# A change to a kernel

A Trainium2 kernel in raw Bass. Each change is traced through the code before it is run; then its result is given, and at the end why.

## The inputs

From the reference program:

~~~python
D_MODEL = 1024
BATCH = 1
SEQ = 256
DEPTH = 2
GRID_W = 64
CTX_LEN = 256
BLOCK = 128
WINDOW = 128
ROPE_THETA = 10000.0
A_HQ = 8
A_HKV = 2
A_HD = 64
B_H = 4
B_HD = 64
B_VD = 2 * B_HD
C_HQ = 8
C_HKV = 2
C_HD = 128
N_EXPERTS = 16
N_GROUPS = 4
EXPERTS_PER_GROUP = N_EXPERTS // N_GROUPS
TOP_K = 2
D_EXPERT = 512
N_EVEN = (DEPTH + 1) // 2
N_ODD = DEPTH // 2
ALPHA = (2 * DEPTH) ** 0.25
BETA = (8 * DEPTH) ** -0.25
LN_EPS = 1e-5
QK_EPS = 1e-6
SUBLN_EPS = 1e-5
EVEN_SPLITS = (A_HQ * A_HD, A_HKV * A_HD, A_HKV * A_HD, B_H * 2 * B_HD, B_H * 2 * B_HD, B_H * B_VD)
EVEN_IN = sum(EVEN_SPLITS)
EVEN_OUT = A_HQ * A_HD + B_H * B_VD
ODD_SPLITS = (C_HQ * C_HD, C_HKV * C_HD, C_HKV * C_HD)
ODD_IN = sum(ODD_SPLITS)
ODD_OUT = C_HQ * C_HD
DEPTH_2 = 4
N_MIXERS = 3
N_META = 16
NORM_EPS = 1e-6
FOX_HEADS = 16
FOX_HEAD_DIM = D_MODEL // FOX_HEADS
FOX_Q_BLOCK = 128
FOX_IN = 4 * D_MODEL + FOX_HEADS
GLA_HEADS = 4
GLA_DK = D_MODEL // 2 // GLA_HEADS
GLA_GATE_RANK = 16
def setup_inputs(seed=0):
    out = dict(first_inputs(seed))
    for name, value in second_inputs(seed + 1).items():
        if name != "x":
            out[name + "_2"] = value
    return out
def setup_inputs(seed=0):
    import zlib
    import numpy as np
    out = dict(_drawn_inputs(seed))
    spreads = {}
    factors = {'sink_logits': 8.0,
     'lam_k1': 8.0,
     'lam_q2': 5.041,
     'lam_k2': 6.836,
     'subln_g': 5.642,
     'q_norm_g': 8.0,
     'k_norm_g': 8.0,
     'fox_q_gain_2': 8.0,
     'fox_k_gain_2': 8.0,
     'gla_o_gain_2': 4.885,
     'gdn_o_gain_2': 7.314}
    for name, (base, spread) in spreads.items():
        noise = np.random.default_rng([zlib.crc32(name.encode()), seed]).standard_normal(out[name].shape)
        drawn = base * np.exp(spread * noise) if base else spread * noise
        out[name] = jnp.asarray(drawn.astype(out[name].dtype))
    for name, factor in factors.items():
        out[name] = (out[name] * factor).astype(out[name].dtype)
    return out
~~~

## The kernel

This version passes the check below. Parts that the changes do not touch are left out, as marked.

~~~python
from contextlib import ExitStack
import numpy as np
import concourse.bass as bass
from concourse import mybir
F32 = mybir.dt.float32
F32R = mybir.dt.float32r
U32 = mybir.dt.uint32
ACT = mybir.ActivationFunctionType
ALU = mybir.AluOpType
AX_X = mybir.AxisListType.X
P = 128
D = 1024
KC = D // P
SEQ = 256
CTX = 256
T1 = CTX + SEQ
# ... lines 17 to 22 left out
EXPERTS, GROUPS, D_EXPERT = 16, 4, 512
CAPACITY = 128
# ... lines 25 to 30 left out
SLOTS = 6
ROOM = 22048
SPLIT_SLOTS = 3
SLOT = 2048
WIDE = 256
LEVELS = 7
SMALL_COLS = [
    ("cond", KC * 14), ("b_mod", 96), ("ident", 128), ("ln_g", 32), ("ln_b", 32), ("norm_mix", 32), ("norm_ffn", 32),
    ("meta", KC * META), ("w_router", KC * EXPERTS), ("b_router", EXPERTS), ("sink", 8), ("lam", 256),
    ("subln_g", 1), ("qn_g", 1), ("kn_g", 1), ("fox_wf", 2 * KC * 16), ("fox_bf", 32), ("fox_qg", 2), ("fox_kg", 2),
    ("gla_wa", KC * 16), ("gla_w2", 512), ("gla_ba", 4), ("gla_og", 2),
# ... lines 42 to 48 stand in the diff
for _name, _cols in SMALL_COLS:
    SMALL_AT[_name] = (_at, _cols)
    _at += _cols
SMALL = _at
URGENT = SMALL_AT["ln_g"][0]
# ... lines 54 to 61 stand in the diff
    inv = (np.float32(ROPE_THETA) ** (-np.arange(quarter, dtype=np.float32) / np.float32(quarter))).astype(np.float32)
    ang = {0: (n // GRID_W).astype(np.float32)[None, :] * inv[:, None],
           1: (n % GRID_W).astype(np.float32)[None, :] * inv[:, None]}
    cos = np.zeros((P, SEQ), np.float32)
    sin = np.zeros((P, SEQ), np.float32)
# ... lines 67 to 69 left out
        half, q = divmod(r, quarter)
# ... lines 71 to 78 left out
def shape_constants():
# ... lines 80 to 91 left out
    for l in range(LEVELS):
        h = 1 << l
        lv[:, l, :] = ((i[:, None] // (2 * h) == i[None, :] // (2 * h))
                       & (i[:, None] // h % 2 == 0) & (i[None, :] // h % 2 == 1))
    c["levels"] = lv.reshape(P, LEVELS * P)
# ... lines 97 to 103 stand in the diff
    def __init__(self, sem, numbers):
        self.sem, self.numbers, self.n = sem, numbers, 0
    def mark(self, *name):
        self.n += 1
        self.numbers[name] = self.n
        return 1
    def at(self, *name):
        return self.numbers.get(name, 1)
class Core:
    def __init__(self, nc, ctx, dram, values):
        self.nc, self.ctx, self.dram, self.values = nc, ctx, dram, values
# ... lines 115 to 121 left out
        with ExitStack() as scope:
            self.ACC = scope.enter_context(nc.sbuf_tensor("ACC", [P, KC, T1], F32))
        self.ACC_part = ctx.enter_context(nc.sbuf_tensor("ACC_part", [P, KC, T1], F32R))
        self.MOD = self.sbuf("MOD", [P, 96, 2])
        self.small = self.sbuf("small", [P, SMALL])
        with ExitStack() as scope:
# ... lines 128 to 134 stand in the diff
        with ExitStack() as scope:
            self.room_part = scope.enter_context(nc.sbuf_tensor("room_part", [P, self.room_size], F32R))
# ... lines 137 to 140 left out
        with ExitStack() as scope:
            def split(name, shape):
                return [scope.enter_context(nc.sbuf_tensor(f"{name}_{part}", shape, F32R)) for part in ("hi", "lo")]
            self.HS = split("H_split", [P, KC, T1])
            self.AS = split("A_split", [P, 4, T1])
            scope.enter_context(nc.sbuf_tensor("slot_tokens", [P, 2, D], F32))
            self.AT = [scope.enter_context(nc.sbuf_tensor(f"act_T_{part}", [P, 2, P], F32R)) for part in ("hi", "lo")]
# ... lines 148 to 154 stand in the diff
        self.rs = self.stat[:].rearrange("p a t -> p (a t)")[:, 2 * T2:3 * T2]
        self.rs_rows = self.stat[:].rearrange("p a t -> p (a t)")[:, 3 * T2:3 * T2 + 4]
        self.ps = ctx.enter_context(nc.psum_tensor("ps", [P, 8, 512], F32))
# ... lines 158 to 189 left out
    def sbuf(self, name, shape):
        return self.ctx.enter_context(self.nc.sbuf_tensor(name, shape, F32))
    def count(self, name):
        if name not in self.counts:
            self.counts[name] = Count(self.sem(name), self.values.setdefault(name, {}))
        return self.counts[name]
    def sem(self, name):
        return self.ctx.enter_context(self.nc.semaphore(name))
    def s(self, name, rows=P):
        at, n = SMALL_AT[name]
        return self.small[0:rows, at:at + n]
    def carve(self, sizes, reserve=0):
        at, out = 0, {}
# ... lines 203 to 219 left out
        at = view.offset - self.room[:].offset
# ... lines 221 to 232 left out
    def load(self, sp, g, src):
        if g >= SLOTS:
            sem, count = self.release[g - SLOTS]
# ... lines 236 to 249 left out
class StageCount:
    def __init__(self, count, stage):
        self.count, self.stage = count, stage
    def mark(self, *name):
        return self.count.mark(self.stage, *name)
    def at(self, *name):
        return self.count.at(self.stage, *name)
# ... lines 257 to 260 left out
        kind = type(self).__name__
        self.pe, self.act, self.dve = (StageCount(core.count(f"{kind}_{e}"), core.uid) for e in ("tensor", "scalar", "vector"))
        self.tensor_done, self.scalar_done, self.vector_done = (x.count.sem for x in (self.pe, self.act, self.dve))
# ... lines 264 to 278 left out
class ModSlots:
    PER_LAYER = 6 * D // WIDE
    SIDE, FOUR = 4, 4
    def __init__(self, core, first, n, at=None, banks=(4, 5, 7), turned=6):
        assert n % self.FOUR == 0
        self.c, self.first, self.n, self.banks, self.turned = core, first, n, banks, turned
# ... lines 285 to 290 left out
        self.rows = core.room[:, at:at + 2 * WIDE].rearrange("p (j m) -> p j m", j=2)
        self.pick = core.room[:, at - 2 * self.FOUR:at]
    def sync(self, sp, first=0, last=None):
        for s in range(self.n)[first:last]:
            layer, n = divmod(self.first + s, self.PER_LAYER)
# ... lines 296 to 309 left out
        lo = 2 * (self.FOUR - 1 - j)
# ... lines 311 to 342 left out
        for bank in self.banks:
            dve.memset(c.ps[:, bank, 0:WIDE], 0.0)
        dve.tensor_reduce(self.pick, c.s("ident").rearrange("p (g s) -> p s g", g=self.SIDE)[:, 0:2 * self.FOUR, :], AX_X, ALU.add)\
           .then_inc(c.mod_begun, 1)
    def finish(self, dve, done):
        c = self.c
        dve.wait_ge(c.mod_turned, self.m0 + self.n // self.FOUR)
        lo, hi = 2 * self.first, 2 * (self.first + self.n)
        ps = c.ps[:, self.turned, 0:4 * self.n].rearrange("p (c s) -> p c s", s=2)
# ... lines 352 to 360 left out
        for gate in (16, 40, 64, 88):
# ... lines 362 to 364 left out
                   .then_inc(done.count.sem, done.mark("gate"))
class FirstSlots:
# ... lines 367 to 371 left out
        self.rows = core.room[:, self.ROWS:self.ROWS + 2 * WIDE].rearrange("p (j m) -> p j m", j=2)
        self.pick = core.room[:, 0:self.ROWS]
    def place(self, q, j):
        if q == 0:
            return self.c.ring[:, SLOTS - 2 + j, :]
        at = self.ROWS + 2 * WIDE + (2 * (q - 1) + j) * SLOT
# ... lines 378 to 413 left out
        dve.tensor_reduce(self.pick, c.s("ident").rearrange("p (g s) -> p s g", g=self.SIDE)[:, 0:8, :], AX_X, ALU.add)\
# ... lines 415 to 418 left out
        ps = c.ps[:, self.TURNED, 8 * q:8 * q + 8].rearrange("p (j m s) -> p j m s", j=2, m=2)
# ... lines 420 to 427 left out
class Project(Stage):
# ... lines 429 to 445 left out
        _, kind, lo, n, t0, tn, _ = self.items[i]
        rows, cols = (n, tn) if kind == "feature" else (tn, n)
# ... lines 448 to 453 left out
        for i, (s, kind, lo, n, t0, tn, _) in enumerate(self.items):
# ... lines 455 to 468 left out
    def upper(self, act, s):
        c = self.c
        c.arrived(act, self.g0 + s)
        for half in range(2):
            W = slice(half * SLOT // 2, (half + 1) * SLOT // 2)
# ... lines 474 to 497 left out
    def lower(self, dve, s):
        c = self.c
        hi, lo = self.slot_parts(s)
        for half in range(2):
            W = slice(half * SLOT // 2, (half + 1) * SLOT // 2)
# ... lines 503 to 505 left out
    def vector(self, dve):
        norm, T = self.norm, slice(self.t0, self.t1)
        for k in range(KC):
            dve.wait_ge(self.scalar_done, self.act.at("src", k))
            hi, lo = (p[k][:, T] for p in self.parts)
# ... lines 511 to 525 left out
        return act.activation(dst, ps, ACT.Copy, scale=scale)
# ... lines 527 to 530 left out
def feature_items(dst, slots, t0, tn, scale=1.0, first=0):
# ... lines 532 to 536 left out
def token_items(dst, slots, tiles, lo=0, n=WIDE, at=0):
# ... lines 538 to 550 left out
        at = min(range(len(EPS)), key=lambda j: abs(EPS[j] / QK_EPS - 1.0))
        self.eps = core.s("eps")[:, at:at + 1]
# ... lines 553 to 599 left out
        def add(i):
            x = self.rotated[i]
            dve.wait_ge(self.pooled.sem, self.pooled.at(i))
            dve.wait_ge(self.vector_done, self.dve.at("sin", i))
            dve.tensor_tensor(x, x, self.tmp[:, i % 4, :], ALU.add).then_inc(self.vector_done, self.dve.mark("sum", i))
# ... lines 605 to 630 left out
        self.heads, self.gain, self.sq, self.root, self.column, self.after, self.mods = heads, gain, sq, root, column, after, mods
        at = min(range(len(EPS)), key=lambda j: abs(EPS[j] * after * after / eps - 1.0))
        self.eps = core.s("eps")[:, at:at + 1]
# ... lines 634 to 674 left out
class Attention(Stage):
    def __init__(self, core, items, p, s, pT, cols, mods=None, single=0):
# ... lines 677 to 703 left out
        for half in range(2):
# ... lines 705 to 743 left out
    def tensor(self, pe):
        c, N = self.c, len(self.items)
        ident = c.s("ident")
        for step in range(self.steps_through(3)):
# ... lines 748 to 771 left out
            for i in self.due(step, 2):
                it = self.items[i]
                for m, u in enumerate(self.buffers[i]):
# ... lines 775 to 777 left out
                    for b, (lo, n) in enumerate(self.blocks(it)):
                        tr = pe.transpose(c.ps[0:n, 4 + u, b * P:b * P + it["rows"]],
# ... lines 780 to 937 left out
        for q, at in enumerate((384, 256)):
# ... lines 939 to 958 left out
        ins = dve.tensor_copy(self.causal[:, n:T2], c.s("causal"))
# ... lines 960 to 965 left out
class LayerNorm(Stage):
    MEAN, MEANS, SQUARES, ROOTS = 4, 5, 6, 7
    X_SCALAR = {True: (5, 6, 7), False: (0, 1, 2, 3, 4, 5)}
    def __init__(self, core, layer, streams, nxt, experts, shift_to=None, mods=None):
        super().__init__(core)
        self.prepare(layer, 1, streams, nxt, shift_to)
        self.experts, self.mods = experts, mods
        experts.norm = self
    def sync(self, sp):
# ... lines 975 to 981 stand in the diff
        act.wait_ge(self.experts.sum_done, 1)
    def prepare(self, layer, which, streams, nxt, shift_to):
        c = self.c
        self.layer, self.which, self.streams, self.nxt, self.shift_to = layer, which, streams, nxt, shift_to
# ... lines 986 to 993 left out
    def gate(self, k, st):
        return self.c.mod(self.layer, 2 if self.which == 0 else 5, k, st)
    def x_out(self, k):
        at = self.t0 if self.shift_to is None else self.shift_to
# ... lines 998 to 1000 left out
    def z(self, dve, k, y):
        c = self.c
        for st, s0 in self.streams:
            u = slice(s0, s0 + 256)
            ins = dve.scalar_tensor_tensor(c.ACC[:, k, u], y[:, s0 - self.t0:s0 - self.t0 + 256], self.gate(k, st), c.X[:, k, u],
                                           ALU.mult, ALU.add)
        return ins
# ... lines 1008 to 1069 left out
    def columns_vector(self, dve):
        c = self.c
        if self.nxt:
            layer, part = self.nxt
# ... lines 1074 to 1111 left out
class Router(Stage):
# ... lines 1113 to 1115 left out
        self.behind, self.layer, self.t0, self.tn, self.nt, self.m = behind, layer, t0, tn, tn // P, m
        behind.next = self
        self.cleared = core.count("cleared")
# ... lines 1119 to 1121 left out
    def pool(self, pool):
        pool.wait_ge(self.behind.vector_done, self.behind.dve.at("normed", 0))
        pool.memset(self.c.slot_tokens, 0.0).then_inc(self.cleared.sem, self.cleared.mark(self.layer))
        pool.wait_ge(self.cleared.sem, self.cleared.at(self.layer))
    def tensor(self, pe):
        c, nt, ln = self.c, self.nt, self.behind
        at = SMALL_AT["w_router"][0]
# ... lines 1129 to 1134 left out
        def turn(b):
# ... lines 1136 to 1138 left out
            for k in range(4):
                tr = pe.transpose(c.ps[:, 5 + b % 3, k * P:(k + 1) * P],
                                  c.H[:, 4 * half + k, self.t0 + t * P:self.t0 + (t + 1) * P], c.s("ident"))
            tr.then_inc(self.tensor_done, self.pe.mark("token_rows", b))
# ... lines 1143 to 1151 left out
        both = self.m["b"].rearrange("p t e -> p (t e)")
# ... lines 1153 to 1156 left out
        pe.matmul(c.ps[:, 4, 0:nt * 16], c.s("ones"), both[:, 0:nt * 16], start=True, stop=True)\
          .then_inc(self.tensor_done, self.pe.mark("counts"))
# ... lines 1159 to 1165 stand in the diff
            tr = pe.transpose(c.ps[0:16, 1, t * P:(t + 1) * P], self.m["g"][:, t, :], c.s("ident"))
        tr.then_inc(self.tensor_done, self.pe.mark("turned"))
    def scalar(self, act):
# ... lines 1169 to 1174 left out
        for b in range(2 * self.nt):
# ... lines 1176 to 1179 left out
            if half == 1:
                act.wait_ge(self.scalar_done, self.act.at("token_rows", b))
                act.dma_start(c.dram["tokens"][t * P:(t + 1) * P, :], c.token_rows[:, t, :]).then_inc(c.tokens_stored, 16)
        act.wait_ge(self.tensor_done, self.pe.at("turned"))
        rows = self.m["rows"][0:16, 0:self.tn]
        act.activation(rows, c.ps[0:16, 1, 0:self.tn], ACT.Copy).then_inc(self.scalar_done, self.act.mark("rows"))
        act.wait_ge(self.scalar_done, self.act.at("rows"))
        act.dma_start(c.dram["routes"][:, 0:self.tn], rows).then_inc(c.routes_stored, 16)
    def vector(self, dve):
        c, nt, m = self.c, self.nt, self.m
        n = [0]
        def step(ins):
            ins.then_inc(self.vector_done, self.dve.mark("pick", n[0]))
            dve.wait_ge(self.vector_done, self.dve.at("pick", n[0]))
# ... lines 1194 to 1199 left out
        hi, lo = m["hi"][:, 0:nt * 4, :], m["lo"][:, 0:nt * 4, :]
        dve.tensor_tensor(hi, v[:, :, 0:2], v[:, :, 2:4], ALU.max)
        step(dve.tensor_tensor(lo, v[:, :, 0:2], v[:, :, 2:4], ALU.min))
        gs, g2, g3 = (m["gs"][:, j, 0:nt * 4] for j in range(3))
# ... lines 1204 to 1209 left out
        mx = m["mx"][:, 0:nt]
# ... lines 1211 to 1214 left out
        step(dve.tensor_tensor(g2v, g2v, c.s("group_rank").unsqueeze(1).to_broadcast([P, nt, 4]), ALU.mult))
# ... lines 1216 to 1222 left out
        picked = m["g"][:, 0:nt, :]
        for n_pick in range(2):
            pick = m["pick"][:, n_pick, 0:nt, :]
# ... lines 1226 to 1232 left out
        both = m["b"][:, 0:nt, :]
        picks = [m["pick"][:, j, 0:nt, :] for j in range(2)]
        dve.tensor_tensor(both, picks[0], picks[1], ALU.add).then_inc(self.vector_done, self.dve.mark("member"))
        dve.wait_ge(self.vector_done, self.dve.at("member"))
        step(dve.tensor_tensor(a, both, sc, ALU.mult))
# ... lines 1238 to 1249 stand in the diff
        place = m["place"]
        for j, x in enumerate((a, b)):
            dve.tensor_tensor(x, places, picks[j], ALU.mult).then_inc(self.vector_done, self.dve.mark("places", j))
        for j, x in enumerate((a, b)):
            dve.wait_ge(self.vector_done, self.dve.at("places", j))
            dve.reduce_sum(place[:, j, 0:nt], x, AX_X).then_inc(self.vector_done, self.dve.mark("place", j))
        for t in range(nt):
            for j in range(2):
                dve.wait_ge(self.vector_done, self.dve.at("place", j))
                dve.tensor_scalar(self.m["slots"][:, 2 * t + j, :], c.s("slots"), place[:, j, t:t + 1], None, ALU.is_equal)\
                   .then_inc(self.vector_done, self.dve.mark("slots", t, j))
        dve.wait_ge(self.tensor_done, self.pe.at("counts"))
        step(dve.reduce_sum(m["gs"][:, 0, 0:16], c.ps[:, 4, 0:nt * 16].rearrange("p (t e) -> p e t", e=16), AX_X))
# ... lines 1263 to 1270 stand in the diff
    def __init__(self, core, t0, tn, groups, gate, up, down, gates=0):
        super().__init__(core)
        self.t0, self.tn, self.N = t0, tn, groups
        self.src = {"G": gate, "U": up, "D": down}
# ... lines 1275 to 1306 left out
    def at(v, i, per_round):
        return v if i is None else v + i * per_round
    def load(self, sp, kind, n, i=None):
        c, g = self.c, self.g0 + self.pos(kind, n)
        offset = (lambda size: (n // 2) * size) if i is None else (lambda size: i * size + (n // 2) * size)
        if i is None:
            sem, count = c.release[g - SLOTS]
            sp.wait_ge(sem, count)
        else:
            sp.wait_ge(c.mm_done, i * 24 + (self.through(g - self.g0) - 24))
# ... lines 1317 to 1322 stand in the diff
        def step(n, i=None):
            self.load(sp, "G", n + 1, i)
# ... lines 1325 to 1330 stand in the diff
            step(1, i)
# ... lines 1332 to 1344 left out
        def wide(kind, n, i=None):
# ... lines 1346 to 1386 left out
    def scalar(self, act):
        c, tn = self.c, self.tn
        def upper(kind, n, i=None):
# ... lines 1390 to 1394 left out
            for half in range(2):
                C = slice(half * SLOT // 2, (half + 1) * SLOT // 2)
                act.activation(self.parts(p)[0][:, C], c.ring[:, g % SLOTS, C], ACT.Copy).then_inc(c.hi_done, 1)
# ... lines 1398 to 1437 left out
    def vector(self, dve):
        c, tn = self.c, self.tn
        Ah, Al = c.AS
        def lower(kind, n, i=None, halves=(0, 1)):
            p = self.pos(kind, n)
            for half in halves:
                C = slice(half * SLOT // 2, (half + 1) * SLOT // 2)
                hi, lo = (w[:, C] for w in self.parts(p))
# ... lines 1446 to 1448 left out
        def gated(n, i=None):
# ... lines 1450 to 1466 left out
            for u in range(2):
                dve.wait_ge(c.mul_done, product(self.ops - 1, u))
                hi = Ah[:, 2 * (n % 2) + u, 0:tn].bitcast(F32)
                dve.tensor_tensor(Al[:, 2 * (n % 2) + u, 0:tn], c.stat[:, u, 0:tn], hi, ALU.subtract)\
                   .then_inc(c.gated_done, 1)
        def add(n, js, i=None):
            for j in js:
                dve.wait_ge(c.mm_done, self.at(self.result("D", n) + j + 1, i, 24))
                dve.wait_ge(c.add_done, self.at(self.d0 + 8 * (n - 1) + j + 1, i, 16))
                acc = c.ACC[:, j, self.t0:self.t0 + tn]
                dve.tensor_tensor(acc, acc, c.ps[:, 4 + j % 4, 0:tn], ALU.add).then_inc(c.add_done, 1)
# ... lines 1478 to 1506 left out
class Experts(FeedForward):
    def __init__(self, core, t0, tn, groups, gate, up, down, gates, router):
        super().__init__(core, t0, tn, groups, gate, up, down, gates)
        self.nt, self.router = tn // P, router
        c, L = core, gates
        self.layer = gates - 1
        self.rows_in = [c.sem(f"rows_in{L}_{j}") for j in range(2)]
        self.rows_turned = c.sem(f"rows_turned{L}")
        self.xe_hi = c.sem(f"xe_hi{L}")
        self.xe_lo = c.sem(f"xe_lo{L}")
        self.sparse_silu = c.sem(f"sparse_silu{L}")
        self.sparse_prod = c.sem(f"sparse_prod{L}")
        self.prod_turned = c.sem(f"prod_turned{L}")
        self.ahi_done = c.sem(f"ahi_done{L}")
        self.alo_done = c.sem(f"alo_done{L}")
# ... lines 1522 to 1539 stand in the diff
            eng.wait_ge(self.rows_in[j], 16 * EXPERTS // 2)
            eng.wait_ge(self.rows_out[j], 16 * EXPERTS // 2)
    def either(self, eng, name, dense, gathered):
        flag = eng.value_load(self.c.flag[0:1, 0:1], min_val=0, max_val=1)
        with eng.If(flag):
            for sem, count in self.moved_by_gathered()[name]:
                eng.sem_inc(sem, count)
# ... lines 1547 to 1549 left out
        with eng.Else():
            gathered(eng)
            eng.drain()
            for sem, count in self.moved_by_dense()[name]:
                eng.sem_inc(sem, count)
# ... lines 1555 to 1569 left out
    def vector(self, dve):
        def dense(dve):
            super(Experts, self).vector(dve)
            self.mods.begin(dve)
            added = StageCount(self.c.count(f"dense_mods{self.layer}"), 0)
            self.mods.finish(dve, added)
            dve.wait_ge(added.count.sem, added.at("gate"))
# ... lines 1577 to 1583 left out
    def sums(self, pe, t):
# ... lines 1585 to 1589 left out
                    mm = pe.matmul(c.ps[32 * q:32 * q + 32, norm.MEAN, 0:norm.w], c.s("ones")[:, 0:32], c.ACC[:, k, q0:q0 + norm.w],
                                   start=(k == 0), stop=(k == KC - 1))
# ... lines 1592 to 1599 stand in the diff
            if e >= 2:
# ... lines 1601 to 1610 stand in the diff
            if e + 4 < EXPERTS:
                fetch(e + 4)
# ... lines 1613 to 1620 stand in the diff
        at = self.at
        C = CAPACITY
        def half_ready(p, half, i):
            pe.wait_ge(c.lo_done, at(self.L0 + 2 * p + half + 1, i, 24))
        def up(kind, n, i=None):
# ... lines 1626 to 1643 left out
        def rows(e, half, i=None):
# ... lines 1645 to 1648 left out
            for k in range(4):
                f = 4 * half + k
                tr = pe.transpose(c.ps[:, self.row_bank(e, half), k * P:(k + 1) * P], c.slot_tokens[:, e % 2, f * P:(f + 1) * P], c.s("ident"))
            tr.then_inc(self.rows_turned, 1)
        def turn(n, i=None):
# ... lines 1654 to 1656 left out
            for u in range(2):
                tr = pe.transpose(c.ps[:, 6, u * P:(u + 1) * P], c.stat[0:C, n % 2, u * P:(u + 1) * P], c.s("ident"))
            tr.then_inc(self.prod_turned, 1)
        def down(n, i=None):
            p = self.pos("D", n)
            wh, wl = (w.rearrange("p (k m) -> p k m", k=2) for w in self.parts(p))
            if n % 2 == 0 and n > 0:
                pe.wait_ge(self.ye_done, at(n, i, 4))
# ... lines 1665 to 1696 left out
            for n in range(8, 12):
                step(n, i)
# ... lines 1699 to 1712 stand in the diff
                self.sums(pe, t - 1)
        pe.wait_ge(self.z_done, self.nt)
        self.sums(pe, self.nt - 1).then_inc(self.sum_done, 1)
    def out_bank(self, t, half):
        return (2 * t + half) % 4
    def gathered_scalar(self, act):
        c, N, nt, at = self.c, self.N, self.nt, self.at
        C = CAPACITY
        def upper(kind, n, i=None):
# ... lines 1722 to 1726 left out
            for half in range(2):
                W = slice(half * SLOT // 2, (half + 1) * SLOT // 2)
                act.activation(self.parts(p)[0][:, W], c.ring[:, g % SLOTS, W], ACT.Copy).then_inc(c.hi_done, 1)
        def silu(n, i=None):
# ... lines 1731 to 1733 left out
            act.activation(c.stat[0:C, n % 2, 0:WIDE], c.ps[0:C, n % 2, 0:WIDE], ACT.Silu).then_inc(self.sparse_silu, 1)
        def xhi(e, half, i=None):
            act.wait_ge(self.rows_turned, at(2 * e + half + 1, i, 4))
# ... lines 1737 to 1744 left out
        def ye(e, i=None):
# ... lines 1746 to 1748 left out
            for half in range(2):
                act.activation(c.slot_out[0:C, e % 2, half * 512:(half + 1) * 512], c.ps[0:C, 4 + half, :], ACT.Copy)\
                   .then_inc(self.ye_done, 1)
# ... lines 1752 to 1783 left out
        ye(EXPERTS - 1)
# ... lines 1785 to 1793 stand in the diff
        def lower(kind, n, i=None):
            p = self.pos(kind, n)
            for half in range(2):
                W = slice(half * SLOT // 2, (half + 1) * SLOT // 2)
                hi, lo = (w[:, W] for w in self.parts(p))
# ... lines 1799 to 1801 left out
        def xlo(e, half, i=None):
            dve.wait_ge(self.xe_hi, at(2 * e + half + 1, i, 4))
            hi, lo = (x[:, e % 2, 4 * half:4 * half + 4, :] for x in self.Xe)
            dve.tensor_tensor(lo, c.ps[:, self.row_bank(e, half), :].rearrange("p (k s) -> p k s", k=4), hi.bitcast(F32), ALU.subtract)\
               .then_inc(self.xe_lo, 1)
        def product(n, i=None):
            dve.wait_ge(c.mm_done, at(self.through(self.pos("U", n)), i, 48))
# ... lines 1809 to 1815 stand in the diff
            dve.tensor_tensor(self.aT[1], c.ps[:, 6, 0:WIDE].rearrange("p (k s) -> p k s", k=2), self.aT[0].bitcast(F32), ALU.subtract)\
               .then_inc(self.alo_done, 1)
        def step(n, i=None):
            more = n % 2 == 1 and n // 2 + 2 < EXPERTS
# ... lines 1820 to 1847 left out
        self.mods.begin(dve)
# ... lines 1849 to 1858 stand in the diff
            for k in range(KC):
                if k % 4 == 0:
                    dve.wait_ge(self.out_turned, 2 * t + k // 4 + 1)
                ins = dve.scalar_tensor_tensor(c.ACC[:, k, U], c.ps[:, self.out_bank(t, k // 4), k % 4 * P:(k % 4 + 1) * P],
# ... lines 1863 to 1872 stand in the diff
class Normed(Stage):
# ... lines 1874 to 1877 left out
    def split_scalar(self, act):
        c = self.c
        for k in range(KC):
            if self.ready:
                self.ready(act, k)
            act.activation(self.parts[0][k], c.X[:, k, self.T], ACT.Copy, scale=self.gain[:, k:k + 1])\
               .then_inc(self.scalar_done, self.act.mark("hi", k))
            act.activation(self.sq[k], c.X[:, k, self.T], ACT.Square).then_inc(self.scalar_done, self.act.mark("sq", k))
    def split_vector(self, dve):
        for k in range(KC):
            hi, lo = (p[k] for p in self.parts)
            dve.wait_ge(self.scalar_done, self.act.at("hi", k))
# ... lines 1890 to 1916 left out
class Stream:
# ... lines 1918 to 1930 left out
    def upper(self, act, s, halves=(0, 1)):
# ... lines 1932 to 1935 left out
        for half in halves:
            W = slice(half * SLOT // 2, (half + 1) * SLOT // 2)
            act.activation(self.slot_parts(s)[0][:, W], c.ring[:, g % SLOTS, W], ACT.Copy).then_inc(c.hi_done, 1)
    def lower(self, dve, s, halves=(0, 1)):
        c = self.c
        hi, lo = self.slot_parts(s)
        for half in halves:
            W = slice(half * SLOT // 2, (half + 1) * SLOT // 2)
# ... lines 1944 to 1947 left out
        _, kind, lo, n, t0, tn, _ = self.items[i]
        rows, cols = (n, tn) if kind == "feature" else (tn, n)
        return self.c.ps[0:rows, i % 4, 0:cols]
    def moved(self, i):
        engine = self.items[i][6].engine
# ... lines 1953 to 1955 left out
        s, kind, lo, n, t0, tn, _ = self.items[i]
# ... lines 1957 to 1997 left out
    def __init__(self, core, src, parts, sources, layer, streams, nxt, attention=None):
# ... lines 1999 to 2052 left out
class NormProject(Stream, Normed):
    def __init__(self, core, gain, sources, items, sq, behind=None, zero=(), values=None):
# ... lines 2055 to 2077 left out
                mm.then_inc(self.tensor_done, self.pe.mark("rows"))
# ... lines 2079 to 2093 left out
                act.wait_ge(self.tensor_done, self.pe.at("rows"))
# ... lines 2095 to 2128 left out
    def turn_values(self, pe, i):
        first, _, buffers = self.values
        for j in (i, i + 1):
            pe.wait_ge(*self.moved(j))
        for t, (t0, tn) in enumerate(TILES2):
            for j in (i, i + 1):
                tr = pe.transpose(self.value_bank(i, t)[0:tn, (j - i) * P:(j - i + 1) * P], buffers[:, (j - first) % 4, t0:t0 + tn],
# ... lines 2136 to 2138 left out
        first, rows, _ = self.values
# ... lines 2140 to 2250 left out
            dve.tensor_reduce(m["pick"], c.s("ident").rearrange("p (g h) -> p h g", g=self.SIDE)[:, 0:16, :], AX_X, ALU.add)\
# ... lines 2252 to 2287 left out
class AddProject(Stream, Stage):
    def __init__(self, core, src, factor, sources, first, attention=None, spare=None):
        super().__init__(core)
        T = slice(first, T2)
# ... lines 2292 to 2297 left out
        self.src, self.factor, self.T, self.first = [src[:, k, T] for k in range(KC)], factor, T, first
# ... lines 2299 to 2305 left out
    def added(self, eng, k):
# ... lines 2307 to 2346 left out
class SwiGlu(Normed):
    def __init__(self, core, gain, first, gate, up, down, behind):
        super().__init__(core)
        groups = D_FF // WIDE
        T = slice(first, T2)
        acc = core.ACC[:].rearrange("p k t -> p (k t)")
        room = core.room_part
# ... lines 2354 to 2375 left out
    def added(self, eng, k):
# ... lines 2377 to 2394 left out
    def at(v, i, per_round):
        return v if i is None else v + i * per_round
    def load(self, sp, kind, n, i=None):
        c, g = self.c, self.g0 + self.pos(kind, n)
        offset = (lambda size: (n // 2) * size) if i is None else (lambda size: i * size + (n // 2) * size)
        if i is None:
            sem, count = c.release[g - SLOTS]
# ... lines 2402 to 2428 left out
        def wide(kind, n, i=None):
# ... lines 2430 to 2480 left out
    def upper(self, act, kind, n, i=None):
# ... lines 2482 to 2488 left out
        for half in range(2):
# ... lines 2490 to 2517 left out
    def lower(self, dve, kind, n, i=None, halves=(0, 1)):
        c, p = self.c, self.pos(kind, n)
        for half in halves:
# ... lines 2521 to 2554 left out
        def add(n, js, i=None):
            for j in js:
                dve.wait_ge(c.mm_done, self.at(self.result("D", n) + j + 1, i, 24))
                dve.wait_ge(c.add_done, self.at(self.d0 + 8 * (n - 1) + j + 1, i, 16))
                dve.tensor_tensor(c.X[:, j, T], c.X[:, j, T], c.ps[:, 4 + j % 4, 0:tn], ALU.add).then_inc(c.add_done, 1)
# ... lines 2560 to 2603 left out
        self.slots = FirstSlots(core)
# ... lines 2605 to 2625 left out
        _, kind, lo, n, t0, tn, _ = self.items[i]
        rows, cols = (n, tn) if kind == "feature" else (tn, n)
# ... lines 2628 to 2630 left out
        s, _, lo, n, t0, tn, _ = self.items[i]
# ... lines 2632 to 2641 left out
        slots = self.slots
# ... lines 2643 to 2720 left out
        for layer, w in enumerate((fox[:, 0], gla, gdn, fox[:, 1])):
# ... lines 2722 to 2804 left out
class GlaProject(NormProject):
# ... lines 2806 to 2817 left out
        v, half = self.view(x, l), 1 << l
# ... lines 2819 to 2821 left out
    def pairs(self, pe, l):
        c, m = self.c, self.m
        q, k = (m["Q"], m["K"]) if l < 0 else (m["M"][l % 2], m["M"][l % 2])
        for u in range(8):
            h, t0 = u % 4, META + P * (u // 4)
            if l <= 4:
                for g in range(4):
                    T = slice(t0 + 32 * g, t0 + 32 * g + 32)
# ... lines 2830 to 2912 left out
    def out_bank(self, u):
        return self.c.ps[:, 4 + (u + 2) % 4, :]
# ... lines 2915 to 2988 left out
    def beside_vector(self, dve, i):
# ... lines 2990 to 2993 left out
        if i == 2:
# ... lines 2995 to 2999 left out
            levels = c.s("levels").rearrange("p (l t) -> p l t", l=LEVELS)
# ... lines 3001 to 3040 left out
        if i == 16:
            dve.wait_ge(self.scalar_done, self.act.at("gone"))
            T = slice(0, META + P)
            dve.tensor_tensor(m["KE"][:, :, T], m["KE"][:, :, T], m["K"][:, :, T], ALU.mult).then_inc(self.vector_done, self.dve.mark("rest"))
            T = slice(META, T2)
# ... lines 3046 to 3048 left out
            dve.tensor_copy(m["S"][0].rearrange("p (a n) -> p a n", a=2), c.ps[:, 6:8, :]).then_inc(self.vector_done, self.dve.mark("state", 0))
# ... lines 3050 to 3053 left out
                ins = dve.scalar_tensor_tensor(m["S"][1][:, H], m["S"][0][:, H], m["ebl"][:, h:h + 1],
                                               c.ps[:, 4 + h // 2, 256 * (h % 2):256 * (h % 2) + 256], ALU.mult, ALU.add)
# ... lines 3056 to 3259 left out
class GdnChunk(Stage):
    GROUPS = (range(0, 4), range(4, 8))
# ... lines 3262 to 3347 left out
    def vector(self, dve):
        c, m, t0, n = self.c, self.m, self.t0, self.tn
        T = slice(t0, t0 + n)
# ... lines 3351 to 3358 left out
        levels = c.s("levels").rearrange("p (l t) -> p l t", l=LEVELS)
        ident = c.s("ident")[0:n, 0:n].unsqueeze(1)
# ... lines 3361 to 3477 left out
def first_stack(c):
# ... lines 3479 to 3546 left out
    behind = yield from experts(c, norm, 1, CTX, SEQ, 44)
    yield LayerNorm(c, 1, [(1, CTX)], None, behind, shift_to=META)
def experts(c, behind, layer, t0, tn, first):
# ... lines 3550 to 3556 stand in the diff
    def rows(name):
        w = d[name][layer].rearrange("e s p m -> (e s p) m")
        def src(offset, half):
            return w[bass.ds(offset(4 * P) + half * 2 * P, 2 * P), :].rearrange("(b p) m -> p b m", p=P)
# ... lines 3561 to 3794 left out
    return arrays
def program(nc, arrays, numbers, limit=None):
# ... lines 3797 to 3803 stand in the diff
def kernel(**inputs):
    import concourse.bacc as bacc
# ... lines 3806 to 3813 left out
~~~

## The check

Each version is built for the chip and then run in the instruction-level simulator with its race detector on. The run must end, and the outputs must be finite and agree with the reference within bounds. A version can fail by a data race, a semaphore race, a deadlock, NaN or inf, wrong values, a read of memory that it has not written, or a refusal by the build. The simulator fills memory that was never written with NaN and refuses most reads of bytes that still belong to an earlier tile.

## Change 1, to the kernel above

~~~diff
--- before.py
+++ after.py
@@ -42,7 +42,7 @@
     ("gdn_wab", KC * 16), ("gdn_conv", 96), ("gdn_alog", 8), ("gdn_dt", 8), ("gdn_og", 1),
     ("ones", 128), ("ones64", 128), ("rot64", 128), ("rot128", 128), ("upto", 128),
     ("cos64", 256), ("sin64", 256), ("cos128", 256), ("sin128", 256), ("window", 256), ("causal", 128),
-    ("levels", LEVELS * 128), ("group_rank", 4), ("expert_rank", 16), ("slots", P), ("entry", 16), ("eps", 6),
+    ("levels", LEVELS * 128), ("group_rank", 4), ("expert_rank", 16), ("slots", P), ("entry", 8), ("eps", 6),
 ]
 SMALL_AT = {}
 _at = 0
@@ -54,8 +54,7 @@
 NO_ROW = 4096
 def route_entries():
     token = np.arange(P)[:, None, None] + P * np.arange(4)[None, :, None]
-    rows = np.stack([token + 0 * np.arange(2), token + T1 * np.arange(2)], -1)
-    return (rows - NO_ROW).astype(np.float32)
+    return (token + 0 * np.arange(2) - NO_ROW).astype(np.float32)
 def rope_tables(hd):
     n = np.arange(SEQ)
     quarter = hd // 4
@@ -97,7 +96,7 @@
     c["group_rank"] = np.broadcast_to(np.arange(4, 0, -1, dtype=np.float32), (P, 4))
     c["eps"] = np.broadcast_to(np.array(EPS, np.float32), (P, len(EPS)))
     c["slots"] = np.broadcast_to(i.astype(np.float32) + 1.0, (P, P))
-    c["entry"] = route_entries().reshape(P, 16)
+    c["entry"] = route_entries().reshape(P, 8)
     c["expert_rank"] = np.broadcast_to(np.arange(16, 0, -1, dtype=np.float32), (P, 16))
     return c
 class Count:
@@ -128,7 +127,7 @@
             self.stat = scope.enter_context(nc.sbuf_tensor("stat", [P, 2, 512], F32))
         self.stat_part = ctx.enter_context(nc.sbuf_tensor("stat_part", [P, 2, 512], F32R))
         self.flag = ctx.enter_context(nc.sbuf_tensor("flag", [P, 1], mybir.dt.int32))
-        self.table = self.sbuf("route_table", [P, EXPERTS * 4])
+        self.table = self.sbuf("route_table", [P, EXPERTS * 2])
         self.room_size = ROOM
         with ExitStack() as scope:
             self.room = scope.enter_context(nc.sbuf_tensor("room", [P, self.room_size], F32))
@@ -148,7 +147,7 @@
         self.slot_tokens = self.room[:, 3 * KC * T1:3 * KC * T1 + 2 * D].rearrange("p (b d) -> p b d", b=2)
         self.token_rows = self.room[:, 2 * KC * T1:3 * KC * T1].rearrange("p (t d) -> p t d", t=4)
         self.slot_out = self.room[:, 0:2 * D].rearrange("p (b d) -> p b d", b=2)
-        self.token_out = self.room[:, 0:8 * D].rearrange("p (j t d) -> p j t d", j=2, t=4)
+        self.token_out = self.room[:, 0:4 * D].rearrange("p (t d) -> p t d", t=4)
         self.h_flat = self.H_part[:].rearrange("p k t -> p (k t)")
         spare = [self.h_flat[:, j * T2:(j + 1) * T2] for j in range(2 * KC - 1)]
         self.x_parts = [spare[0:KC], spare[KC:] + [self.stat_part[:, 0, 0:T2]]]
@@ -975,7 +974,7 @@
         if self.mods:
             self.mods.sync(sp, 0, 2)
         for t in range(self.experts.nt):
-            sp.wait_ge(self.experts.outputs_in[t], 32)
+            sp.wait_ge(self.experts.outputs_in[t], 16)
         if self.mods:
             self.mods.sync(sp, 2)
     def summed_up(self, act):
@@ -1159,7 +1158,7 @@
         for t in range(nt):
             for j in range(2):
                 pe.wait_ge(self.vector_done, self.dve.at("slots", t, j))
-                mm = pe.matmul(c.ps[:, 2, 0:48], self.m["slots"][:, 2 * t + j, :], self.m["words"][:, 2 * t + j, :],
+                mm = pe.matmul(c.ps[:, 2, 0:32], self.m["slots"][:, 2 * t + j, :], self.m["words"][:, 2 * t + j, :],
                                start=(t == 0 and j == 0), stop=(t == nt - 1 and j == 1))
         mm.then_inc(self.tensor_done, self.pe.mark("table"))
         for t in range(nt):
@@ -1238,12 +1237,11 @@
         step(dve.reduce_sum(mx, a, AX_X))
         step(dve.reciprocal(mx, mx))
         step(dve.tensor_tensor(picked, a, mxb16, ALU.mult))
-        words = self.m["words"].rearrange("p (t j) (w e) -> p t j w e", j=2, w=3)[:, 0:nt]
-        entry = c.s("entry").rearrange("p (t j w) -> p t j w", t=4, j=2)[:, 0:nt]
+        words = self.m["words"].rearrange("p (t j) (w e) -> p t j w e", j=2, w=2)[:, 0:nt]
+        entry = c.s("entry").rearrange("p (t j) -> p t j", t=4)[:, 0:nt]
         for j in range(2):
-            for w in range(2):
-                dve.tensor_tensor(words[:, :, j, w, :], picks[j], entry[:, :, j, w].unsqueeze(2).to_broadcast([P, nt, 16]), ALU.mult)
-            ins = dve.tensor_tensor(words[:, :, j, 2, :], picked, picks[j], ALU.mult)
+            dve.tensor_tensor(words[:, :, j, 0, :], picks[j], entry[:, :, j].unsqueeze(2).to_broadcast([P, nt, 16]), ALU.mult)
+            ins = dve.tensor_tensor(words[:, :, j, 1, :], picked, picks[j], ALU.mult)
         ins.then_inc(self.vector_done, self.dve.mark("words"))
         dve.wait_ge(self.tensor_done, self.pe.at("places"))
         places = c.ps[:, 3, 0:nt * 16].rearrange("p (t e) -> p t e", e=16)
@@ -1263,8 +1261,8 @@
         step(dve.reduce_max(mx[:, 0:1], m["gs"][:, 0, 0:16], AX_X))
         dve.tensor_scalar(c.flag[:, 0:1], mx[:, 0:1], float(CAPACITY), None, ALU.is_gt)
         dve.wait_ge(self.tensor_done, self.pe.at("table"))
-        dve.tensor_scalar(c.table[:, 0:32].bitcast(U32), c.ps[:, 2, 0:32], float(NO_ROW), None, ALU.add)
-        dve.tensor_copy(c.table[:, 32:48], c.ps[:, 2, 32:48]).then_inc(self.vector_done, self.dve.mark("table"))
+        dve.tensor_scalar(c.table[:, 0:16].bitcast(U32), c.ps[:, 2, 0:16], float(NO_ROW), None, ALU.add)
+        dve.tensor_copy(c.table[:, 16:32], c.ps[:, 2, 16:32]).then_inc(self.vector_done, self.dve.mark("table"))
     def table_ready(self, eng):
         eng.wait_ge(self.vector_done, self.dve.at("table"))
 class FeedForward(Stage):
@@ -1317,6 +1315,8 @@
         src = self.src[kind](offset, n % 2)
         dst = c.ring[:, g % SLOTS, :].rearrange("p (k m) -> p k m", k=src.shape[1])
         sp.dma_start(dst, src).then_inc(c.ring_full[g % SLOTS], 16)
+    def clear_outputs(self, sp):
+        pass
     def sync(self, sp):
         self.load(sp, "G", 0)
         self.load(sp, "U", 0)
@@ -1325,6 +1325,7 @@
             self.load(sp, "U", n + 1, i)
             self.load(sp, "D", n, i)
         step(0)
+        self.clear_outputs(sp)
         step(1)
         with sp.Fori(1, self.R) as i:
             step(0, i)
@@ -1522,18 +1523,23 @@
         self.ye_done = c.sem(f"ye_done{L}")
         self.rows_out = [c.sem(f"rows_out{L}_{j}") for j in range(2)]
         self.outputs_in = [c.sem(f"outputs_in{L}_{t}") for t in range(4)]
-        self.picks_added = c.sem(f"picks_added{L}")
+        self.cleared_out = c.sem(f"cleared_out{L}")
         self.out_turned = c.sem(f"out_turned{L}")
         self.z_done = c.sem(f"z_done{L}")
         self.sum_done = c.sem(f"sum_done{L}")
         self.Xe = [a[:].rearrange("p (b a) (k s) -> p b (a k) s", b=2, s=P) for a in c.AS]
         self.aT = [a[:] for a in c.AT]
+    def clear_outputs(self, sp):
+        c = self.c
+        sp.wait_ge(self.router.cleared.sem, self.router.cleared.at(self.layer))
+        for t in range(self.nt):
+            sp.dma_start(c.dram["outputs"][t * P:(t + 1) * P, :], c.slot_tokens[:, t % 2, :]).then_inc(self.cleared_out, 16)
     def moved_by_dense(self):
         c, N = self.c, self.N
         return {"pe": [], "act": [(c.silu_done, 2 * N), (self.scalar_done, KC)],
                 "dve": [(self.vector_done, KC), (c.mul_done, 2 * self.ops * N), (c.gated_done, 2 * N), (c.add_done, KC + KC * N)]}
     def moved_by_gathered(self):
-        return {"pe": [(self.rows_turned, 2 * EXPERTS)], "act": [(self.ye_done, 2 * EXPERTS)] + [(sem, 32) for sem in self.outputs_in[:self.nt]],
+        return {"pe": [(self.rows_turned, 2 * EXPERTS)], "act": [(self.ye_done, 2 * EXPERTS)] + [(sem, 16) for sem in self.outputs_in[:self.nt]],
                 "dve": []}
     def rows_landed(self, eng):
         for j in range(2):
@@ -1592,8 +1598,8 @@
         return mm
     def row_bank(self, e, half):
         return 6 if e == 0 and half == 1 else 7
-    def index(self, e, word):
-        return self.c.table[:, EXPERTS * word + e:EXPERTS * word + e + 1].bitcast(U32)
+    def index(self, e):
+        return self.c.table[:, e:e + 1].bitcast(U32)
     def pool(self, pool):
         c, nt, L = self.c, self.nt, self.layer
         def fetch(e):
@@ -1601,10 +1607,11 @@
                 pool.wait_ge(self.rows_turned, 2 * (e - 1))
                 pool.wait_ge(self.rows_in[e % 2], 16 * (e // 2))
             pool.indirect_dma_start(c.slot_tokens[:, e % 2, :], None, c.dram["tokens"],
-                                    bass.IndirectOffsetOnAxis(self.index(e, 0), 0), bounds_check=T1 - 1, oob_is_err=False)\
+                                    bass.IndirectOffsetOnAxis(self.index(e), 0), bounds_check=T1 - 1, oob_is_err=False)\
                 .then_inc(self.rows_in[e % 2], 16)
         self.router.table_ready(pool)
         pool.wait_ge(c.tokens_stored, 16 * (4 * L + nt))
+        pool.wait_ge(self.cleared_out, 16 * nt)
         for e in range(4):
             fetch(e)
         for e in range(EXPERTS):
@@ -1613,8 +1620,8 @@
             if e > 0:
                 pool.wait_ge(self.rows_out[(e - 1) % 2], 16 * ((e - 1) // 2 + 1))
             pool.wait_ge(self.ye_done, 2 * (e + 1))
-            pool.indirect_dma_start(c.dram["outputs"], bass.IndirectOffsetOnAxis(self.index(e, 1), 0),
-                                    c.slot_out[:, e % 2, :], None, bounds_check=2 * T1 - 1, oob_is_err=False)\
+            pool.indirect_dma_start(c.dram["outputs"], bass.IndirectOffsetOnAxis(self.index(e), 0),
+                                    c.slot_out[:, e % 2, :], None, bounds_check=T1 - 1, oob_is_err=False, compute_op=ALU.add)\
                 .then_inc(self.rows_out[e % 2], 16)
     def gathered_tensor(self, pe):
         c, N = self.c, self.N
@@ -1699,14 +1706,16 @@
         for n in range(N - 4, N):
             step(n, last=(n == N - 1))
         self.mods.tensor(pe, 0, 1)
+        added = StageCount(self.c.count(f"gathered_mods{self.layer}"), 0)
+        pe.wait_ge(added.count.sem, added.at("gate"))
         for t in range(self.nt):
-            pe.wait_ge(self.picks_added, t + 1)
+            pe.wait_ge(self.outputs_in[t], 16)
             if t >= 2:
                 pe.wait_ge(self.z_done, t - 1)
             for half in range(2):
                 for k in range(4):
                     f = 4 * half + k
-                    tr = pe.transpose(c.ps[:, self.out_bank(t, half), k * P:(k + 1) * P], c.token_out[:, 0, t, f * P:(f + 1) * P], c.s("ident"))
+                    tr = pe.transpose(c.ps[:, self.out_bank(t, half), k * P:(k + 1) * P], c.token_out[:, t, f * P:(f + 1) * P], c.s("ident"))
                 tr.then_inc(self.out_turned, 1)
             if t > 0:
                 pe.wait_ge(self.z_done, t)
@@ -1785,9 +1794,7 @@
         self.mods.scalar(act, 0, 1)
         self.rows_landed(act)
         for t in range(nt):
-            for j in range(2):
-                act.dma_start(c.token_out[:, j, t, :], c.dram["outputs"][j * T1 + t * P:j * T1 + (t + 1) * P, :])\
-                   .then_inc(self.outputs_in[t], 16)
+            act.dma_start(c.token_out[:, t, :], c.dram["outputs"][t * P:(t + 1) * P, :]).then_inc(self.outputs_in[t], 16)
     def gathered_vector(self, dve):
         c, N, nt, at = self.c, self.N, self.nt, self.at
         C = CAPACITY
@@ -1809,7 +1816,7 @@
             dve.wait_ge(self.sparse_silu, at(n + 1, i, 4))
             act = c.stat[0:C, n % 2, 0:WIDE]
             e = n // 2
-            gate = c.table[0:C, 2 * EXPERTS + e:2 * EXPERTS + e + 1] if i is None else c.table[0:C, bass.ds(i * 2 + (2 * EXPERTS + e), 1)]
+            gate = c.table[0:C, EXPERTS + e:EXPERTS + e + 1] if i is None else c.table[0:C, bass.ds(i * 2 + (EXPERTS + e), 1)]
             dve.scalar_tensor_tensor(act, act, gate, c.ps[0:C, 2 + n % 2, 0:WIDE], ALU.mult, ALU.mult).then_inc(self.sparse_prod, 1)
         def alo(n, i=None):
             dve.wait_ge(self.ahi_done, at(n + 1, i, 4))
@@ -1849,10 +1856,6 @@
         added = StageCount(c.count(f"gathered_mods{self.layer}"), 0)
         self.mods.finish(dve, added)
         dve.wait_ge(added.count.sem, added.at("gate"))
-        def add(t):
-            dve.wait_ge(self.outputs_in[t], 32)
-            first, second = (c.token_out[:, j, t, :] for j in range(2))
-            dve.tensor_tensor(first, first, second, ALU.add).then_inc(self.picks_added, 1)
         def z(t):
             st = [st for st, s0 in self.norm.streams if s0 <= self.t0 + t * P][-1]
             U = self.tile(t)
@@ -1863,10 +1866,7 @@
                                                self.norm.gate(k, st), c.X[:, k, U], ALU.mult, ALU.add)
             ins.then_inc(self.z_done, 1)
         for t in range(nt):
-            add(t)
-            if t > 0:
-                z(t - 1)
-        z(nt - 1)
+            z(t)
 class Move:
     def __init__(self, engine, fn, then=None):
         self.engine, self.fn, self.then = engine, fn, then
@@ -3550,7 +3550,7 @@
     d = c.dram
     nt = tn // P
     m = c.carve({"sc": (4, 16), "sel": (4, 16), "ta": (4, 16), "tb": (4, 16), "g": (4, 16), "b": (nt, 16),
-                 "pick": (2, 4, 16), "place": (2, 4), "slots": (8, P), "words": (8, 48), "hi": (16, 2), "lo": (16, 2), "gs": (3, 16), "mx": (4,),
+                 "pick": (2, 4, 16), "place": (2, 4), "slots": (8, P), "words": (8, 32), "hi": (16, 2), "lo": (16, 2), "gs": (3, 16), "mx": (4,),
                  "side": (16,), "rows": (512,)})
     router = Router(c, behind, layer, t0, tn, m)
     yield router
@@ -3797,7 +3797,7 @@
     dram = {name: nc.dram_tensor(f"in_{name}", a.shape, F32, kind="ExternalInput").ap() for name, a in arrays.items()}
     dram["routes"] = nc.dram_tensor("routes", (EXPERTS, T1), F32, kind="Internal").ap()
     dram["tokens"] = nc.dram_tensor("tokens", (T1, D), F32, kind="Internal").ap()
-    dram["outputs"] = nc.dram_tensor("outputs", (2 * T1, D), F32, kind="Internal").ap()
+    dram["outputs"] = nc.dram_tensor("outputs", (T1, D), F32, kind="Internal").ap()
     dram["spread"] = nc.dram_tensor("spread", (32, T2), F32, kind="Internal").ap()
     dram["outT"] = nc.dram_tensor("out_xT", (D, SEQ), F32, kind="ExternalOutput").ap()
     build(nc, dram, numbers, limit)
~~~

### Trace

1. Hunks in order.
- `entry` goes from 16 to 8 columns; `route_entries` keeps one word per (token, j).
- `route_table` goes from 64 to 32 columns.
- `token_out` becomes `room[0:4*D]`, shape (t, d).
- LayerNorm's SP wait on `outputs_in[t]` goes from 32 to 16.
- The table matmul writes bank 2 columns 0:32; `words` has w=2; the table is copied as 0:16 and 16:32.
- New hook `clear_outputs`, called between `step(0)` and `step(1)` on SP. Semaphore `cleared_out` replaces `picks_added`.
- `moved_by_gathered` gives 16 per `outputs_in`.
- `index(e)` loses its word; Pool waits on `cleared_out`; the scatter adds, with bound T1-1.
- PE waits on the `gathered_mods` gate and on `outputs_in[t]`.
- ACT issues one load per tile; the gate column moves to 16+e; DVE loses `add(t)`.
- DRAM `outputs` halves to (T1, D).

2. Route words. `token` has shape (128,4,1); adding `0 * np.arange(2)` gives (128,4,2), and the reshape to (P,8) fits the new 8 columns. `rearrange("p (t j) -> p t j", t=4)` gives j=2. Each `words` row has 32 columns: w=0 at 0:16, w=1 at 16:32. The loop writes w=0 and w=1 for both j and all t below nt, and the matmul reads rows 2t+j for exactly those. Every byte read is written, and the last write carries the `words` mark as before.

3. Table values. For a filled slot exactly one one-hot row contributes token-4096; adding `NO_ROW` gives the token. An empty slot gives 4096. These are small integers, exact in fp32. Index columns are 0:16. The gates at 16:32 are read as `EXPERTS + e`, and in the loop as `i * 2 + (EXPERTS + e)`; for N=32, e=15 the column is 31, the last. No reader of columns 32 and up remains in the printed lines.

4. Scatter bounds. Index 4096 exceeds T1-1 = 511, and `oob_is_err=False` skips it. Layer 0 tokens are 0..511; with tn=256 in layer 1 they are 0..255, matching ACT's rows `t * P:(t + 1) * P`. Could one DMA repeat a row? The Trainium skill's DMA page warns that duplicates within an accumulating scatter lose addends. A token's two picks are different experts, and each expert has its own DMA. Within expert e each member token has its own place, so valid rows are unique.

5. Two accumulating DMAs on one row. The same page says nothing holds the bytes between read and write, so the earlier semaphore must be awaited. Scatter e is preceded by `pool.wait_ge(self.rows_out[(e - 1) % 2], 16 * ((e - 1) // 2 + 1))`. e=1 waits `rows_out[0]` >= 16; e=2 waits `rows_out[1]` >= 16; e=9 waits `rows_out[0]` >= 80; e=15 waits `rows_out[0]` >= 128. Each semaphore has only the awaited scatter as its newest increment, so full completion is meant. The issuing engine is Pool, where DMA accumulation is allowed.

6. Who writes `outputs` before the first add? SP waits `router.cleared` at this layer, fired by the Pool memset of `slot_tokens`, and sends nt copies of [128,1024] zeros. These cover rows 0..511 or 0..255. `cleared_out` reaches 16*nt, and Pool waits for exactly that total before any fetch. That orders zeroing before scatter 0 and the zero reads before `fetch(0)` overwrites `slot_tokens`. Several DMAs share `cleared_out`, but only the complete total is awaited, so no partial count misleads.

7. Does the zero source survive until SP reads it? `slot_tokens` is room 12288..14335. `token_rows` is 8192..12287 and `slot_out` is 0..2047, so neither touches it. The printed gathered writer is `fetch`, held by step 6. In the dense branch no printed wait uses `cleared_out`; which room columns its split weights occupy is left out, so that point stays open.

8. SP blocking. Before the new wait SP has issued G0, U0, G1, U1, D0. The memset waits for `behind.vector_done` "normed" 0, work of the preceding LayerNorm, whose `sync` is earlier in SP's stream. The loads held back (G2, U2, D1 onward) belong to these experts. No cycle follows: Router's memset needs none of them. The fetches in turn wait only for the zero copies just issued.

9. DRAM reuse across layers. Layer 1's zeroing must follow layer 0's loads from `outputs`. LayerNorm's `sync` on SP waits `outputs_in[t]` >= 16 for all nt tiles, and those loads follow `rows_landed`, which waits both `rows_out` for 16*8 = 128. The old reads and adds are finished when SP reaches layer 1.

10. ACT loads. Destination `token_out[:, t, :]` covers room 0..4095 and overlaps `slot_out`; `rows_landed` closes the scatter reads first. One DMA gives 16; PE and SP wait 16, and the dense compensation is 16 too. Counts agree.

11. PE's new waits. Before, `picks_added` >= 1 came from DVE after `dve.wait_ge(added.count.sem, added.at("gate"))` and after `outputs_in[0]`. Now PE waits for that same gate number and for `outputs_in[0]` directly. Both conditions were implied by the old wait, so no new cycle appears: `mods.tensor(pe, 0, 1)` still precedes them. The gate wait also covers what the removed wait covered for PSUM: DVE's expert reads of banks 2 and 3 lie earlier in its FIFO queue. `c.count` returns one shared Count, to PE and DVE alike.

12. PSUM reuse in the tail. `out_bank`: t=0 uses 0,1; t=1 uses 2,3; t=2 returns to 0,1 after `z_done` >= 1; t=3 to 2,3 after `z_done` >= 2. DVE runs z(0), z(1), z(2), z(3), each behind `out_turned` 2t+1 and 2t+2. PE transposes tile 1 before waiting `z_done` 1 for sums(0), and the final wait is nt. For nt=2 the sequence ends the same way. Sums use bank 4, outside 0..3. Without `add`, `z` reads only PSUM, MOD and X; MOD is closed by the retained gate wait and PSUM by `out_turned`.

13. Could the adding scatter lose or double a contribution? Each token row starts at zero and receives its gated row from two experts in separate ordered DMAs; the result equals the former `first + second` to fp32 rounding. Skipped slots write nothing. Stale slot rows remain finite, since both buffers were zeroed or fetched.

14. Weighing. No certain fault was found. The riskiest access is the read-modify-write of `outputs`, closed by the per-expert `rows_out` wait together with `pool.wait_ge(self.cleared_out, 16 * nt)`. The remaining doubt is the dense branch's room layout, which is not printed, and the builder's handling of the adding scatter. The forecast is a pass.

Verdict before the run: it passes the check (chance of passing: 82 in 100).

### Result

The version passed the check. It also gave the right result on a Trainium2 chip.

## Why change 1 passed

A near version failed with a data race:

~~~text
PsumBankConflict: PSUM bank conflict (core 0): PE WRITE(ps) and the earlier DVE READ(ps) both use PSUM bank 3, partitions 0-31, and nothing orders them: the earlier instruction is DVE instruction #742 and engine PE is only synchronized with DVE instructions through #740.
Prior Instruction I-25176 : DVE TensorTensor out=[dt.float32@MOD_set+129:[[192, 128], [2, 8]]] in=[dt.float32@ps_set+1537:[[4096, 128], [2, 8]], dt.float32@small_set+176:[[5288, 128], [1, 8]]] op=AluOpType.add  update:S[gathered_mods0]++1
[cut]
~~~

From that version to this one:

~~~diff
--- before.py
+++ after.py
@@ -1707,4 +1707,6 @@
             step(n, last=(n == N - 1))
         self.mods.tensor(pe, 0, 1)
+        added = StageCount(self.c.count(f"gathered_mods{self.layer}"), 0)
+        pe.wait_ge(added.count.sem, added.at("gate"))
         for t in range(self.nt):
             pe.wait_ge(self.outputs_in[t], 16)
~~~

The fragile place is the transposes into `self.out_bank(t, half)` at the gathered tail. DVE's `self.mods.finish(dve, added)` reads a PSUM bank; the message puts that read at `ps_set+1537`, and 1537 = 3·512 + 1, so bank 3. `out_bank` gives banks 2 and 3 for t=1, and PE reaches them with no `z_done` wait, since that applies only from t >= 2.

Formerly `picks_added` came from DVE after `finish`, so it ordered PE behind those reads as well as behind the loaded rows. The change removes it. `pe.wait_ge(self.outputs_in[t], 16)` follows only ACT's load, which says nothing of DVE's `finish`.

The near version lacked exactly `pe.wait_ge(added.count.sem, added.at("gate"))`. Its message names DVE #742, whose update is `S[gathered_mods0]++1`, while PE was synchronized only through #740. The PE writer is likely the t=1, half=1 transpose; the message does not print it. The gate wait sits on that same semaphore at DVE's last mark, so it covers #742.

The deciding rule comes from the message and the Trainium skill's PSUM page: two engines on one bank and quadrant must be ordered. The adding scatter is kept right by the `rows_out` wait before each expert after the first and the full `cleared_out` wait.

The trace in hindsight. The forecast was right. Step 11 decided it: it kept the gate wait as PE's order behind DVE before banks 0 to 3 are rewritten. Its account is incomplete. It credits the wait with "DVE's expert reads of banks 2 and 3", while the message names the read in the modulation finish, bank 3, DVE #742, as the one that is bare without it. Step 12 likewise tests bank reuse only among the output tiles. Step 8's last sentence is false as worded: the fetches also wait for `table_ready` and `tokens_stored`, and from e = 2 on for `rows_turned` and `rows_in`. The pass shows that no deadlock came of these. The recounts hold: `rows_out` 16, 16, 80, 128; room columns 12288 to 14335; gate column 31. Step 7 left the dense branch's room layout open, on left-out lines; the pass does not show which branch ran. The pass, and the right result on the chip, settle step 14's doubt about the adding scatter if the gathered branch ran.

To carry over. When a semaphore from one engine is replaced by a DMA's semaphore, list everything that engine had done before the old increment, PSUM reads of unrelated helpers included, and find for each reused bank a wait that still covers it.
